# Transformer stack with retention, several attention kinds and mixture-of-experts layers

A Trainium2 kernel in Tile, and a series of changes to it. Each change is traced through the code, then its result is given.

The kernel keeps a 256-token activation `x` in SBUF and runs two blocks of layers over it, adding each layer's output back into `x`. Most weights arrive by DMA into `raw` tiles; `unit` splits the ones it loads into a high part copied on ScalarE and a remainder subtracted on VectorE, and TensorE accumulates the products in PSUM. In the first block the modulation columns are computed by closures: `mod` appends four steps per column to `self.queue`, and `spare` and `fill` pop them between other work by the counts in `PLAN0`, `PLAN1` and `MF`. Each second step leaves a closure in `self.finish` that writes half of the column. The tile framework tracks accesses to tiles and generates the semaphores and slot waits between engines, while the order in which the Python code issues writes and reads remains the author's task.

## The inputs

The reference program's inputs, by name, type and shape:

~~~text
x: float32 [1, 256, 1024]
c: float32 [1, 1024]
positions: int32 [1, 256]
a_norm_g: float32 [1, 1024]
a_w_in: float32 [1, 1024, 3088]
a_b_f: float32 [1, 16]
a_w_o: float32 [1, 1024, 1024]
kv_norm_g: float32 [1024]
kv_w_mod: float32 [1024, 2048]
kv_b_mod: float32 [2048]
kv_w_down: float32 [1024, 288]
kv_latent_g: float32 [256]
kv_w_up: float32 [256, 2048]
b_norm_g: float32 [1, 1024]
b_w_dq: float32 [1, 1024, 768]
b_q_norm_g: float32 [1, 768]
b_w_uq: float32 [1, 768, 1536]
b_w_o: float32 [1, 1024, 1024]
w_mod: float32 [2, 1024, 6144]
b_mod: float32 [2, 6144]
ffn_norm_g: float32 [2, 1024]
router_w: float32 [1024, 16]
router_bias: float32 [16]
exp_w_gate: float32 [2, 16, 1024, 512]
exp_w_up: float32 [2, 16, 1024, 512]
exp_w_down: float32 [2, 16, 512, 1024]
final_norm_g: float32 [1024]
rel_bias_2: float32 [32, 16]
norm1_2: float32 [4, 1024]
norm2_2: float32 [4, 1024]
w_up_2: float32 [4, 1024, 4096]
w_down_2: float32 [4, 4096, 1024]
ret_w_in_2: float32 [2, 1024, 6144]
ret_w_out_2: float32 [2, 2048, 1024]
moba_w_in_2: float32 [1, 1024, 3072]
moba_q_norm_2: float32 [1, 64]
moba_k_norm_2: float32 [1, 64]
moba_w_out_2: float32 [1, 1024, 1024]
diff_w_in_2: float32 [1, 1024, 3072]
diff_q_norm_2: float32 [1, 64]
diff_k_norm_2: float32 [1, 64]
diff_lambda_2: float32 [1, 4, 64]
diff_subln_2: float32 [1, 128]
diff_w_out_2: float32 [1, 1024, 1024]
~~~

## The kernel

This version passes the check below. Parts that the changes do not touch are left out, as marked.

~~~python
import math
from contextlib import ExitStack, contextmanager
import numpy as np
import concourse.bass as bass
import concourse.tile as tile
from concourse import mybir
from concourse._compat import with_exitstack
F32 = mybir.dt.float32
F32R = mybir.dt.float32r
BF = mybir.dt.bfloat16
I32 = mybir.dt.int32
AF = mybir.ActivationFunctionType
OP = mybir.AluOpType
AX = mybir.AxisListType
PSUM = bass.MemoryType.PSUM
D = 1024
S = 256
NT = S // 128
EPS = 1e-6
NEG = -1e30
UNIT = 2048
EARLY = 2
MF = {13: 2, 14: 2, 15: 4}
PLAN0 = [0,0,3,5,0,0,1,0,0,0,7,1,1,0,0,0,1,1,4,2]
PLAN1 = [0, 0, 0, 0, 5, 0, 0, 5, 0, 0, 5, 5]
ORDER = "aggsduusd"
def shape_constants():
    f = np.float32
    p = np.arange(128)
    ident = np.eye(128, dtype=f)
    inv = f(10000.0) ** (-np.arange(0, 256, 2, dtype=f) / f(256))
    ang = (np.arange(S, dtype=f)[:, None] * inv[None, :].astype(f)).astype(f)
    cos, sin = np.cos(ang).T.astype(f), np.sin(ang).T.astype(f)
    dec = np.zeros((128, 4, S), np.float64)
    rel = np.arange(S)[None, :] - p[:, None]
    for h in range(4):
        lg = math.log(1.0 - 2.0 ** (-5.0 - h))
        dec[:, h] = np.where(rel >= 0, np.exp(np.maximum(rel, 0) * lg), 0.0) / 16.0
    tri = (p[:, None] <= p[None, :]).astype(f)
    stri = (p[:, None] < p[None, :]).astype(f)
    causal = np.where(p[:, None] >= p[None, :], 0.0, NEG).astype(f)
    chunk = np.where(p[:, None] // 64 >= p[None, :] // 64, 0.0, NEG).astype(f)
    ret = np.concatenate([cos, sin, dec.reshape(128, -1).astype(f)], axis=1)
    slot = np.broadcast_to(np.arange(64, dtype=f), (128, 64))
    fold = np.concatenate([np.eye(64, dtype=f)] * 2, axis=0)
    first = np.concatenate([tri, stri, causal, chunk, slot, fold, (p % 64)[:, None].astype(f)], axis=1)
    j = np.arange(384)
    dist = np.maximum(255 - j, 0)
    nf = np.maximum(dist, 1).astype(f)
    large = 16 + (np.log(nf / f(16)) / f(math.log(64.0)) * f(16)).astype(np.int32)
    bucket = np.where(dist < 16, dist, np.minimum(large, 31))
    oh = (bucket[None, :] == np.arange(32)[:, None]).astype(f)
    fut = np.zeros((32, 384), f)
    fut[:16, 256:] = NEG
    inv16 = f(10000.0) ** (-np.arange(16, dtype=f) / f(16))
    rope = np.zeros((32, 16), f)
    rope[:] = inv16
    narrow = np.concatenate([oh, fut, rope], axis=1)
    sel = np.zeros((16, 16, 128), f)
    for h in range(16):
        sel[h, h] = 1.0
    return {"ident": ident, "ret": ret, "first": first, "narrow": narrow,
            "sel": sel.reshape(16, 2048)}
class Net:
    def __init__(self, ctx, tc, I, C, out):
        self.ctx, self.tc, self.nc, self.I, self.out = ctx, tc, tc.nc, I, out
        nc = self.nc
        e = ctx.enter_context
        self.ph = "pre"
        self.queue, self.plan = [], []
        self.finish = lambda: None
        self.one = e(tc.tile_pool(name="one", bufs=1))
        self.raw = e(tc.tile_pool(name="raw", bufs=5))
        self.hp = e(tc.tile_pool(name="hp", bufs=1))
        self.cm = e(tc.tile_pool(name="cm", bufs=2))
        self.sm = e(tc.tile_pool(name="sm", bufs=3))
        self.c = self.one.tile([128, 8], F32, name="c")
        nc.sync.dma_start(self.c, I["c"].rearrange("b (k p) -> p (b k)", p=128))
        self.ident = self.one.tile([128, 128], F32, name="ident")
        nc.sync.dma_start(self.ident, C["ident"])
        self.C = C
        self.x = self.one.tile([128, NT, D], F32, name="x")
    def bank(self, tag):
        return self.ps.tile([128, 512], F32, name="%s__%s_" % (tag, self.ph), tag=tag, bufs=self.banks[tag])
    def pacc(self):
        return self.bank("acc")
    def ppj(self):
        return self.bank("pj")
    def pat(self):
        return self.bank("at")
    def psc(self):
        return self.bank("sc")
    def load(self, ap, k, n):
        raw = self.raw.tile([128, UNIT], F32, name="raw", tag="raw")
        rv = raw[:, :k * n].rearrange("p (k n) -> p k n", k=k)
        self.nc.sync.dma_start(rv, ap)
        return rv
    def unit(self, ap, k, n):
        nc = self.nc
        r = self.load(ap, k, n).rearrange("p k n -> p (k n)")
        wh, wl = [], []
        step = max(1, self.part // n)
        for k0 in range(0, k, step):
            m = min(step, k - k0)
            h = self.hl.tile([128, self.part], F32R, name="wh", tag="wh")
            l = self.hl.tile([128, self.part], F32R, name="wl", tag="wl")
            p = r[:, k0 * n:(k0 + m) * n]
            nc.scalar.copy(h[:, :m * n], p)
            nc.vector.tensor_tensor(l[:, :m * n], p, h[:, :m * n].bitcast(F32), OP.subtract)
            wh += [h[:, i * n:i * n + n] for i in range(m)]
            wl += [l[:, i * n:i * n + n] for i in range(m)]
        return wh, wl
    def rows(self, w, k0, kn, c0, cn):
        return w[k0 * 128:(k0 + kn) * 128, c0:c0 + cn].rearrange("(k p) n -> p k n", p=128)
    def tok_mm(self, ps, hT, tok, unit, kn, k0, first, last):
        mm = self.nc.tensor.matmul
        hi, lo = hT
        wh, wl = unit
        t = slice(tok * 128, tok * 128 + 128)
        for k in range(kn):
            mm(ps, hi[:, k0 + k, t], wh[k], start=first and k == 0, stop=False)
            mm(ps, hi[:, k0 + k, t], wl[k], start=False, stop=False)
            mm(ps, lo[:, k0 + k, t], wh[k], start=False, stop=last and k == kn - 1)
    def feat_mm(self, ps, hT, unit, kn, c0, cn=128):
        mm = self.nc.tensor.matmul
        hi, lo = hT
        wh, wl = unit
        c = slice(c0, c0 + cn)
        for k in range(kn):
            mm(ps, wh[k][:, c], hi[:, k, :], start=k == 0, stop=False)
            mm(ps, wh[k][:, c], lo[:, k, :], start=False, stop=False)
            mm(ps, wl[k][:, c], hi[:, k, :], start=False, stop=k == kn - 1)
    def acc_mm(self, acc, aT, units, first, last):
        mm = self.nc.tensor.matmul
        hi, lo = aT
        n = len(units)
        for tok in range(NT):
            t = slice(tok * 128, tok * 128 + 128)
            for half in range(2):
                c = slice(half * 512, half * 512 + 512)
                ps = acc[tok][half]
                for u, (wh, wl) in enumerate(units):
                    for k in range(2):
                        s = hi[:, 2 * u + k, t]
                        mm(ps, s, wh[k][:, c], start=first and u == 0 and k == 0, stop=False)
                        mm(ps, s, wl[k][:, c], start=False, stop=False)
                        mm(ps, lo[:, 2 * u + k, t], wh[k][:, c], start=False,
                           stop=last and u == n - 1 and k == 1)
# ... lines 149 to 158 left out
    def new_hT(self, k=8, tag="hT"):
        hi = self.hp.tile([128, k, S], F32R, name="hTh", tag=tag + "h")
        lo = self.hp.tile([128, k, S], F32R, name="hTl", tag=tag + "l")
        return hi, lo
    def new_aT(self, k=4, bufs=2):
        hi = self.wk.tile([128, k, S], F32R, name="aTh", tag="aTh", bufs=bufs)
        lo = self.wk.tile([128, k, S], F32R, name="aTl", tag="aTl", bufs=bufs)
        return hi, lo
    @contextmanager
    def phase(self, name, **banks):
        self.ph = name.replace("_", "")
        self.banks = banks or dict(acc=4, pj=2, at=2)
        with self.tc.tile_pool(name=name, bufs=2, reuse_waits="tile") as p, \
                self.tc.tile_pool(name=name + "_ps", bufs=1, space=PSUM, reuse_waits="tile") as ps:
            self.wk, self.ps = p, ps
            yield
    def bcast_row(self, ap_row, n=D, tag="gb"):
        g = (self.gbs if tag == "gb" else self.wk).tile([128, n], F32, name="gb", tag=tag)
        self.nc.scalar.dma_start(g, bass.AP(tensor=ap_row.tensor, offset=ap_row.offset, ap=[[0, 128], [1, n]]))
        return g
    def rsqrt(self, v, n):
        nc = self.nc
        y = self.sm.tile([128, n], F32, name="rsy", tag="rsy%d" % n)
        a = self.sm.tile([128, n], F32, name="rsa", tag="rsa%d" % n)
        h = self.sm.tile([128, n], F32, name="rsh", tag="rsh%d" % n)
# ... lines 184 to 195 left out
    def rstd(self, srcs, n, scales=None):
# ... lines 197 to 199 left out
        ss = self.sm.tile([128, c, m], F32, name="ss", tag="ss%d_%d" % (c, m))
        for i, pieces in enumerate(srcs):
            for j, p in enumerate(pieces):
                junk = self.jk.tile([128, 512], F32, name="junk", tag="junk")
                w = p.shape[-1]
                nc.scalar.activation(junk[:, :w], p, AF.Square, accum_out=ss[:, i, j:j + 1])
        v = self.sm.tile([128, c], F32, name="var", tag="var%d" % c)
# ... lines 207 to 212 left out
    def prenorm(self, g_row):
# ... lines 214 to 216 left out
        for tok in range(NT):
            for half in range(2):
                c = slice(half * 512, half * 512 + 512)
                xg = self.cm.tile([128, 512], F32, name="xg", tag="xg")
# ... lines 221 to 223 left out
        return hT, r
    def add_x(self, acc, scale=None):
        nc, x = self.nc, self.x
        for tok in range(NT):
            for half in range(2):
                xs = x[:, tok, half * 512:half * 512 + 512]
                if scale is None:
                    nc.vector.tensor_tensor(xs, acc[tok][half], xs, OP.add)
                else:
                    nc.vector.scalar_tensor_tensor(xs, acc[tok][half], scale[:, tok:tok + 1], xs,
                                                   op0=OP.mult, op1=OP.add)
    def pipeline(self, proj, mix, out, n=4, lag=2):
        cur = proj(0)
        aTs = {}
        done = 0
        for g in range(n):
            aTs[g] = mix(g, *cur)
            if g + 1 < n:
                cur = proj(g + 1)
            last = g - lag if g + 1 < n else n - 2
            while done <= last:
                out(done, aTs.pop(done))
                done += 1
        out(n - 1, aTs.pop(n - 1))
    def heads(self, proj, mix, wo, gate=None):
        nc, x = self.nc, self.x
        aT = (self.wk.tile([128, 8, S], F32R, name="aTh", tag="aTh", bufs=1),
              self.wk.tile([128, 8, S], F32R, name="aTl", tag="aTl", bufs=1))
        def add(xs, ps, g):
            if gate is not None:
                t = self.cm.tile([128, 512], F32, name="xg", tag="xg").rearrange("p (t n) -> p t n", t=xs.shape[1])
# ... lines 255 to 282 left out
    def new_acc(self):
        return [[self.pacc() for _ in range(2)] for _ in range(NT)]
    def mlp(self, i):
        with self.phase("mlp%d" % i):
            self._mlp(i)
    def _mlp(self, i):
        nc = self.nc
        hT, r = self.prenorm(self.I["norm2_2"][i])
        r2 = self.sm.tile([128, NT], F32, name="r2", tag="r2")
# ... lines 292 to 294 left out
        def up(c):
            aT = self.new_aT()
            for j in range(2):
# ... lines 298 to 301 left out
                rl = self.wk.tile([128, 512], F32, name="rl", tag="rl")
# ... lines 303 to 309 left out
        def down(c, aT):
            us = [self.unit(self.rows(wd, c * 4 + 2 * j, 2, 0, 1024), 2, 1024) for j in range(2)]
            self.acc_mm(acc, aT, us, c == 0, c == 7)
        def up_tok():
            aT = self.new_aT()
            us = [self.unit(self.rows(wu, 0, 8, j * 256, 256), 8, 256) for j in range(2)]
            for tok in range(NT):
# ... lines 317 to 319 left out
                rl = self.wk.tile([128, 512], F32, name="rl", tag="rl")
# ... lines 321 to 330 left out
    def retention(self, i, j):
        with self.phase("ret%d" % i):
            self._retention(i, j)
    def _retention(self, i, j):
        nc = self.nc
        const = self.wk.tile([128, 1536], F32, name="rconst", tag="rconst", bufs=1)
# ... lines 337 to 342 left out
        def rotary(c0):
# ... lines 344 to 348 left out
            a = self.wk.tile([128, 2, S], F32, name="rota", tag="rota")
            b = self.wk.tile([128, 2, S], F32, name="rotb", tag="rotb")
            o = self.wk.tile([128, 2, S], F32, name="rot", tag="rot", bufs=4)
# ... lines 352 to 356 left out
        def proj(h):
            v = self.wk.tile([128, NT, 512], F32, name="rv", tag="rv")
            g = self.wk.tile([128, NT, 512], F32, name="rg", tag="rg")
# ... lines 360 to 372 left out
        def mix(h, q, k, v, g):
# ... lines 374 to 378 left out
            sd = self.wk.tile([128, 384], F32, name="sd", tag="sd")
# ... lines 380 to 384 left out
            for tok in range(NT):
                po = self.pat()
                nc.tensor.matmul(po, sd[:, tok * 128:tok * 128 + 128], v[:, 0], start=True, stop=tok == 0)
                if tok:
                    nc.tensor.matmul(po, sd[:, 256:384], v[:, 1], start=False, stop=True)
                rt = r[:, tok:tok + 1]
                ss = self.sm.tile([128, 1], F32, name="oss", tag="oss")
                junk = self.jk.tile([128, 512], F32, name="junk", tag="junk")
# ... lines 393 to 396 left out
                og = self.wk.tile([128, 512], F32, name="og", tag="og")
# ... lines 398 to 400 left out
        def out(h, aT):
            us = [self.unit(self.rows(wo, h * 4 + 2 * m, 2, 0, 1024), 2, 1024) for m in range(2)]
            self.acc_mm(acc, aT, us, h == 0, h == 3)
        self.pipeline(proj, mix, out)
        if i == 0:
            self.spread_bias()
        self.add_x(acc)
    def probs(self, q, k, bias, qb, scale=1.0):
        nc = self.nc
        nk = (qb + 1) * 128
        pss = [self.psc() for _ in range(2)]
        for m in range(2):
            for s in range(2):
                h = 2 * m + s
                nc.tensor.matmul(pss[s][:, m * nk:m * nk + nk], q(h)[:, qb * 128:qb * 128 + 128], k(h)[:, 0:nk],
                                 start=True, stop=True)
        out = []
        rs = self.sm.tile([128, 2, 2], F32, name="rs", tag="rs")
        for s in range(2):
            p = self.wk.tile([128, 2, nk], F32, name="p", tag="p%d" % qb)
            mx = self.sm.tile([128, 2], F32, name="m", tag="m")
            for m in range(2):
                nc.vector.tensor_tensor_reduce(p[:, m, :], pss[s][:, m * nk:m * nk + nk], bias(2 * m + s, qb), scale,
                                               -3e38, OP.add, OP.max, mx[:, m:m + 1])
            nc.vector.tensor_scalar(mx, mx, -1.0, None, op0=OP.mult)
            for m in range(2):
                nc.scalar.activation(p[:, m, :], p[:, m, :], AF.Exp, bias=mx[:, m:m + 1], accum_out=rs[:, m, s:s + 1])
            out.append(p)
        nc.vector.reciprocal(rs, rs)
        return out, rs
    def flip(self, blocks):
# ... lines 432 to 436 left out
        t = self.wk.tile([128, 512], F32, name="pT", tag="pT", bufs=2)
        nc.scalar.copy(t[:, :n * 128], pt[:, :n * 128])
        return [t[:, b * 128:b * 128 + 128] for b in range(n)]
    def attend(self, q, k, v, bias, qb, scale=1.0):
        nc = self.nc
        nb = qb + 1
        o = self.wk.tile([128, 256], F32, name="o", tag="o")
# ... lines 444 to 456 left out
    def make_bias(self):
        nc = self.nc
        n = self.mods.tile([32, 768], F32, name="narrow", tag="gate", bufs=1)
        nc.scalar.dma_start(n, self.C["narrow"][:, 0:768])
        self.dist = nc.dram_tensor("bias_by_distance", (16, 384), F32, kind="Internal").ap()
        self.bias = nc.dram_tensor("bias_rows", (16, 128, 385), F32, kind="Internal").ap()
        rb = self.b1.tile([32, 16], F32, name="rb", tag="rb")
# ... lines 464 to 466 left out
        r = self.b1.tile([16, 384], F32, name="bd", tag="bd")
        nc.vector.tensor_tensor(r, ps[:16, :384], n[:16, 384:768], OP.add)
        nc.scalar.dma_start(self.dist, r)
    def spread_bias(self):
        d = self.dist
        for g in range(4):
            self.nc.scalar.dma_start(self.bias[4 * g:4 * g + 4, :, 0:384],
                                     bass.AP(tensor=d.tensor, offset=d.offset + g * 4 * 384,
                                             ap=[[384, 4], [0, 128], [1, 384]]))
    def load_bias(self, g):
        t = self.wk.tile([128, 4, 256], F32, name="bias", tag="bias", bufs=3)
        self.nc.scalar.dma_start(t, bass.AP(tensor=self.bias.tensor, offset=self.bias.offset + g * 4 * 128 * 385 + 127,
                                            ap=[[384, 128], [128 * 385, 4], [1, 256]]))
        return t
    def head_gain(self, ap, factor):
        nc = self.nc
        g = self.sm.tile([128, 1], F32, name="hg", tag="hg")
# ... lines 484 to 488 left out
    def attn_layer(self, i, kind):
        with self.phase(kind, sc=4, pj=2, at=2):
            self._attn_layer(i, kind)
    def _attn_layer(self, i, kind):
# ... lines 493 to 497 left out
        if diff:
# ... lines 499 to 501 left out
            pr = self.wk.tile([128, 2, 64], F32, name="lpr", tag="lam")
            nc.vector.tensor_tensor(pr, lv[:, :, 0, :], lv[:, :, 1, :], OP.mult)
            l2 = self.sm.tile([128, 2], F32, name="l2", tag="l2")
            nc.vector.tensor_reduce(l2, pr, AX.X, OP.add)
            nc.scalar.activation(l2, l2, AF.Exp)
            nlam = self.sm.tile([128, 1], F32, name="nlam", tag="nlam")
# ... lines 508 to 512 left out
        def proj(g):
# ... lines 514 to 517 left out
            ss = self.sm.tile([128, NT, 8], F32, name="qss", tag="qss")
            pss = []
            for tok in range(NT):
# ... lines 521 to 523 left out
                sq = self.wk.tile([128, 512], F32, name="sq", tag="sq")
                nc.scalar.activation(sq, ps, AF.Square, scale=r[:, tok:tok + 1])
                nc.vector.tensor_reduce(ss[:, tok, :], sq.rearrange("p (h d) -> p h d", d=64), AX.X, OP.add)
                qk = self.wk.tile([128, 512], F32, name="qk", tag="qk", bufs=4)
# ... lines 528 to 531 left out
            qT = self.wk.tile([128, 2, S], F32, name="qT", tag="qT", bufs=3)
            kT = self.wk.tile([128, 2, S], F32, name="kT", tag="kT", bufs=3)
# ... lines 534 to 544 left out
            v = self.wk.tile([128, NT, 256], F32, name="v", tag="v", bufs=3)
# ... lines 546 to 550 left out
        def mix(g, aT, qT, kT, v, bias):
            def q(h):
                return qT[h % 2 * 64:h % 2 * 64 + 64, h // 2, :]
            def k(h):
                return kT[h % 2 * 64:h % 2 * 64 + 64, h // 2, :]
            def bq(h, qb):
                return bias[:, h, 128 - qb * 128:256]
            for qb in range(NT):
                nb = qb + 1
                if diff:
                    o = self.wk.tile([128, 256], F32, name="o", tag="o")
# ... lines 562 to 573 left out
                    ss = self.sm.tile([128, 2], F32, name="dss", tag="dss")
                    for dh in range(2):
                        junk = self.jk.tile([128, 512], F32, name="junk", tag="junk")
# ... lines 577 to 588 left out
    def prepare(self):
        nc, I = self.nc, self.I
        nc.scalar.activation(self.c, self.c, AF.Silu)
        rows = self.b1.tile([128, 2, 128], F32, name="vrows", tag="vrows")
# ... lines 593 to 604 left out
        self.cols = self.b1.tile([128, 2, 128], F32, name="vcols", tag="vcols")
# ... lines 606 to 610 left out
        f = self.b1.tile([128, 641], F32, name="first", tag="first")
# ... lines 612 to 614 left out
        self.identb = self.b1.tile([16, 16], BF, name="identb", tag="identb")
        nc.vector.tensor_copy(self.identb, self.ident[0:16, 0:16])
        self.ones = self.b1.tile([128, 128], F32, name="ones", tag="ones")
        nc.vector.memset(self.ones, 1.0)
    def rope(self):
        nc, I = self.nc, self.I
        pi = self.b1.tile([128, NT], I32, name="pi", tag="pi")
        nc.scalar.dma_start(pi, I["positions"].rearrange("b (t p) -> p (b t)", p=128))
        pf = self.b1.tile([128, NT], F32, name="pf", tag="pf")
        nc.vector.tensor_copy(pf, pi)
        inv = self.b1.tile([128, 16], F32, name="inv", tag="inv")
        nc.scalar.dma_start(inv, bass.AP(tensor=self.C["narrow"].tensor, offset=self.C["narrow"].offset + 768,
                                         ap=[[0, 128], [1, 16]]))
        ang = self.b1.tile([128, NT, 16], F32, name="ang", tag="ang")
        n = self.b1.tile([128, NT, 16], F32, name="angn", tag="angn")
# ... lines 630 to 632 left out
        nc.vector.tensor_scalar(n, ang, 1.0 / (2 * math.pi), big, op0=OP.mult, op1=OP.add)
        nc.vector.tensor_scalar(n, n, big, None, op0=OP.subtract)
        c1 = 6.28125
        c2 = float((np.array([2 * math.pi - c1], np.float32).view(np.uint32) & np.uint32(0xfffff000)).view(np.float32)[0])
# ... lines 637 to 639 left out
        s = self.b1.tile([128, NT, 16], F32, name="hs", tag="hs")
# ... lines 641 to 644 left out
        self.rc = self.b1.tile([128, NT, 2, 16], F32, name="rc", tag="rc")
        self.rsn = self.b1.tile([128, NT, 2, 16], F32, name="rsn", tag="rsn")
# ... lines 647 to 649 left out
        nc.vector.tensor_scalar(self.rc, self.rc, 1.0, None, op0=OP.add)
    def column(self, name, k0):
        j, at = self.col[name]
        return self.cols[:, j, at + k0 // 128:at + k0 // 128 + 8]
    def mod(self, w, c0, bias, gain=None):
        nc = self.nc
        self.nmod += 1
        col = self.b1.tile([128, 8], F32, name="mod", tag="mod%d" % self.nmod)
        spot = {}
        def step(u):
            half = u // 2
            r = self.load(self.rows(w, u % 2 * 4, 4, c0 + half * 512, 512), 4, 512)
            if u % 2 == 0:
                spot["acc"] = self.mods.tile([128, 512], F32, name="macc", tag="macc")
            acc = spot["acc"]
            for k in range(4):
                kk = u % 2 * 4 + k
                if kk == 0:
                    i = nc.vector.tensor_scalar(acc, r[:, k, :], self.c[:, 0:1], None, op0=OP.mult)
                else:
                    i = nc.vector.scalar_tensor_tensor(acc, r[:, k, :], self.c[:, kk:kk + 1], acc, op0=OP.mult,
                                                       op1=OP.add)
            with self.tc.issue_after(i.ins):
                self.finish()
            if u % 2:
                self.finish = lambda: total(acc, slice(4 * half, 4 * half + 4))
        def total(acc, c):
            self.finish = lambda: None
            ps = self.pat()
            for f in range(4):
                nc.tensor.matmul(ps[:, f:f + 1], acc[:, f * 128:f * 128 + 128], self.ones[:, 0:1], start=True, stop=True)
            self.mark = nc.vector.tensor_tensor(col[:, c], ps[:, 0:4], bias[:, c], OP.add).ins
            if gain is not None:
                nc.vector.scalar_tensor_tensor(col[:, c], col[:, c], 1.0, gain[:, c], op0=OP.add, op1=OP.mult)
        self.queue += [lambda u=u: step(u) for u in range(4)]
        return col
    def gate(self, col):
        nc = self.nc
        self.finish()
        ps = self.pat()
        nc.tensor.transpose(ps[0:8, 0:128], col, self.ident)
        row = self.b1.tile([8, 128], F32, name="mrow", tag="mrow")
        nc.vector.tensor_copy(row, ps[0:8, 0:128])
        g = self.mods.tile([128, D], F32, name="gate", tag="gate", bufs=1)
        for half in range(2):
            ps = self.pat()
            for k in range(4):
                kk = half * 4 + k
                nc.tensor.matmul(ps[:, k * 128:k * 128 + 128], self.ident[0:8, kk:kk + 1].to_broadcast([8, 128]), row,
                                 start=True, stop=True)
            nc.scalar.copy(g[:, half * 512:half * 512 + 512], ps)
        return g
    def spare(self):
        self.fill(self.plan.pop(0) if self.plan else 0)
    def fill(self, n=None):
        for _ in range(len(self.queue) if n is None else min(n, len(self.queue))):
            self.queue.pop(0)()
        if not self.queue:
            self.finish()
    def split_mod(self, hi, lo, ps, A, SH, k, both=False):
        nc = self.nc
        t = self.mods.tile([128, S], F32, name="hm", tag="hm", bufs=3)
# ... lines 712 to 719 left out
    def modnorm(self, A, SH, diag=None):
        nc, x = self.nc, self.x
        self.finish()
        if diag is None:
            r = self.rstd([[x[:, tok, 0:512], x[:, tok, 512:1024]] for tok in range(NT)], D)
            diag = self.b1.tile([128, NT, 128], F32, name="diag", tag="diag")
# ... lines 726 to 737 left out
    def add_gated(self, acc, G):
        nc, x = self.nc, self.x
        for tok in range(NT):
            for half in range(2):
                c = slice(half * 512, half * 512 + 512)
                t = self.cm.tile([128, 512], F32, name="xg", tag="xg")
                nc.vector.tensor_tensor(t, acc[tok][half], G[:, c], OP.mult)
                nc.vector.tensor_tensor(x[:, tok, c], x[:, tok, c], t, OP.add)
    def forgetting(self, A, SH, G):
        with self.phase("fgt", sc=4, pj=2, at=2):
            self._forgetting(A, SH, G)
    def _forgetting(self, A, SH, G):
# ... lines 750 to 752 left out
        wf = self.wk.tile([128, 8, 16], F32, name="wf", tag="wf", bufs=1)
        nc.scalar.dma_start(wf, self.rows(w, 0, 8, 3072, 16))
        bf = self.bcast_row(I["a_b_f"][0], 16, tag="bf")
        lf = self.wk.tile([128, NT, 16], F32, name="lf", tag="lf", bufs=1)
# ... lines 757 to 762 left out
        z = self.wk.tile([128, NT, 16], F32, name="z", tag="z", bufs=1)
# ... lines 764 to 769 left out
        ncum = self.wk.tile([16, S], F32, name="ncum", tag="ncum", bufs=1)
# ... lines 771 to 775 left out
        def proj(g):
            b0 = self.wk.tile([128, 4, 128], F32, name="b0", tag="b0")
            b1 = self.wk.tile([128, 4, S], F32, name="b1", tag="b1")
# ... lines 779 to 790 left out
            qT = self.wk.tile([128, 2, S], F32, name="qT", tag="qT")
            kT = self.wk.tile([128, 2, S], F32, name="kT", tag="kT")
# ... lines 793 to 800 left out
            v = self.wk.tile([128, NT, 256], F32, name="v", tag="v")
# ... lines 802 to 806 left out
            return qT, kT, v, b0, b1
        def mix(g, aT, qT, kT, v, b0, b1):
            for qb in range(NT):
                o = self.attend(lambda h: qT[h % 2 * 64:h % 2 * 64 + 64, h // 2, :],
# ... lines 811 to 815 left out
    def turn(self, dst, src, cos, sin, shape):
        nc = self.nc
        a = self.wk.tile([128, 4, 2, 16], F32, name="ta", tag="ta")
        b = self.wk.tile([128, 4, 2, 16], F32, name="tb", tag="tb")
# ... lines 820 to 825 left out
    def latent(self, kvA, kvSH, A, SH, G):
        with self.tc.tile_pool(name="lat", bufs=1, reuse_waits="tile") as keep:
# ... lines 828 to 831 left out
    def _latents(self, keep, kvA, kvSH, A, SH):
        nc, I = self.nc, self.I
        hT, diag = self.modnorm(kvA, kvSH)
        ckvT = (keep.tile([128, 2, S], F32R, name="ckh", tag="ckh"),
                keep.tile([128, 2, S], F32R, name="ckl", tag="ckl"))
        lg = self.bcast_row(I["kv_latent_g"], 256, tag="lg")
        us = [self.unit(self.rows(I["kv_w_down"], 4 * m, 4, 0, 288), 4, 288) for m in range(2)]
        kr = keep.tile([128, NT, 2, 16], F32, name="kr", tag="kr", bufs=1)
        cks = []
        for tok in range(NT):
# ... lines 842 to 844 left out
            ck = self.wk.tile([128, 288], F32, name="ck", tag="ck")
            nc.scalar.copy(ck, ps[:, :288])
            cks.append(ck)
            xg = self.cm.tile([128, 512], F32, name="xg", tag="xg")
# ... lines 849 to 858 left out
        for tok in range(NT):
# ... lines 860 to 862 left out
            cq = self.wk.tile([128, 768], F32, name="cq", tag="cq")
# ... lines 864 to 877 left out
    def _latent_heads(self, cqT, ckvT, rq, rkv, kr, G):
        nc, I = self.nc, self.I
        wuq, wup, wo = I["b_w_uq"][0], I["kv_w_up"], I["b_w_o"][0]
        mask = self.wk.tile([128, S], F32, name="lmask", tag="lmask", bufs=1)
        nc.vector.memset(mask[:, 0:128], 0.0)
        nc.vector.tensor_copy(mask[:, 128:256], self.chunk)
        def proj(g):
            uq = [self.unit(self.rows(wuq, 3 * m, 3, g * 384, 384), 3, 384) for m in range(2)]
            qT = self.wk.tile([96, 4, S], F32, name="qT", tag="qT")
            kT = self.wk.tile([96, 4, S], F32, name="kT", tag="kT")
            v = self.wk.tile([128, NT, 4, 64], F32, name="v", tag="v")
            def finish(src, dst, tok):
                pt = self.pat()
                for h in range(4):
                    nc.tensor.transpose(pt[0:96, h * 128:h * 128 + 128], src[:, h, :], self.ident)
                nc.scalar.copy(dst[:, :, tok * 128:tok * 128 + 128],
                               pt[0:96, :].rearrange("p (h t) -> p h t", h=4))
            for tok in range(NT):
# ... lines 896 to 898 left out
                qs = self.wk.tile([128, 4, 96], F32, name="qs", tag="qs")
# ... lines 900 to 906 left out
            for tok in range(NT):
# ... lines 908 to 910 left out
                ks = self.wk.tile([128, 4, 96], F32, name="qs", tag="qs")
# ... lines 912 to 918 left out
        def mix(g, aT, qT, kT, v):
            for qb in range(NT):
                o = self.attend(lambda h: qT[:, h, :], lambda h: kT[:, h, :], lambda kb, h: v[:, kb, h, :],
                                lambda h, qb: mask[:, 128 - qb * 128:256], qb, scale=96 ** -0.5)
                self.to_T(o, aT, 2 * g, qb, n=2)
        self.heads(proj, mix, wo, G)
    CAP = 64
    def route(self, outer, r, rwA, rb, rsh):
        nc, x = self.nc, self.x
        xT = outer.tile([128, 8, 512], F32, name="xT", tag="xgt")[:, :, 0:S]
        lg = self.wk.tile([128, NT, 16], F32, name="lg", tag="lg", bufs=1)
# ... lines 930 to 944 left out
        def t(name, *shape):
            return self.wk.tile([128, *shape], F32, name=name, tag=name, bufs=1)
# ... lines 947 to 979 left out
    def router(self, layer, A, SH):
        nc, I = self.nc, self.I
        rw = self.b1.tile([128, 8, 16], F32, name="rw", tag="rw")
        nc.scalar.dma_start(rw, self.rows(I["router_w"], 0, 8, 0, 16))
        rb = self.b1.tile([128, 16], F32, name="rb1", tag="rb1")
        v = I["router_bias"]
        nc.scalar.dma_start(rb, bass.AP(tensor=v.tensor, offset=v.offset, ap=[[0, 128], [1, 16]]))
        rwA = self.b1.tile([128, 8, 16], F32, name="rwA", tag="rwA")
        nc.vector.tensor_tensor(rwA, rw, A[:, :, None].to_broadcast([128, 8, 16]), OP.mult)
        rsh = self.b1.tile([128, 16], F32, name="rsh", tag="rsh")
# ... lines 990 to 993 left out
        return rwA, rb, rsh
    def moe(self, layer, A, SH, G, router):
        nc = self.nc
        hh, hl = [t.rearrange("p k t -> p (k t)").rearrange("p (t d) -> p t d", t=NT) for t in self.new_hT()]
        with self.phase("moe%d" % layer):
            over, most, G = self._moe(layer, A, SH, G, router, hh, hl)
            n = nc.values_load(most, min_val=0, max_val=S)
        with self.tc.If(n > self.CAP):
            with self.phase("over%d" % layer):
                self._overflow(layer, A, SH, G, hh, hl, over)
    def _moe(self, layer, A, SH, G, router, hh, hl):
        nc, I, x = self.nc, self.I, self.x
        CAP = self.CAP
# ... lines 1007 to 1009 left out
        self.wk = pre.enter_context(self.tc.tile_pool(name="moe_route", bufs=2, reuse_waits="tile"))
        wg, wu, wd = I["exp_w_gate"][layer], I["exp_w_up"][layer], I["exp_w_down"][layer]
        warm = self.sm.tile([128, 1], F32, name="warm", tag="warm")
# ... lines 1013 to 1028 left out
        comb = outer.tile([128, NT, 16], F32, name="combk", tag="combk", bufs=1)
        nc.vector.tensor_copy(comb, comb_)
        most = self.sm.tile([1, 1], I32, name="most", tag="most", bufs=2)
        nc.vector.tensor_reduce(most, ps[0:1, 32:48], AX.X, OP.max)
        pos = outer.tile([128, NT, 16], F32, name="pos", tag="pos", bufs=1)
# ... lines 1034 to 1036 left out
        over = self.sm.tile([128, NT, 16], F32, name="over", tag="over", bufs=2)
# ... lines 1038 to 1041 left out
        posT = outer.tile([16, S], BF, name="posT", tag="posT", bufs=1)
# ... lines 1043 to 1046 left out
        def gather(g, bank=self.pat):
            oh = self.wk.tile([128, NT, 4, CAP], F32R, name="oh", tag="oh", bufs=1)
            xg = self.wk.tile([128, 8, 4, 2 * CAP], F32R, name="xgt", tag="xgt")
            back = self.wk.tile([128, 4, S], F32R, name="back", tag="back")
            cs = self.wk.tile([128, 4], F32, name="cs", tag="cs")
# ... lines 1052 to 1077 left out
            for e in range(4):
                for s in range(2):
                    for tok in range(NT):
                        mm(ps[s * CAP:s * CAP + CAP, e:e + 1], oh[:, tok, e, :].bitcast(F32),
                           comb[:, tok, 4 * g + e:4 * g + e + 1], start=tok == 0, stop=tok == 1)
            nc.vector.tensor_copy(cs, ps[:, 0:4])
        def up(e, w, res, units=()):
            xg = sent[e // 4][0]
            ps = self.ppj()
            for m in range(2):
                wh, wl = units[m] if m < len(units) else self.unit(self.rows(w[e], 4 * m, 4, 0, 512), 4, 512)
                for k in range(4):
                    mm(ps, xg[:, 4 * m + k, e % 4, :], wh[k], start=m == 0 and k == 0, stop=False)
                    mm(ps, xg[:, 4 * m + k, e % 4, :], wl[k], start=False, stop=m == 1 and k == 3)
                if m == 0:
                    yield
            t = self.wk.tile([128, 512], F32, name="gu", tag="gu", bufs=3)
            nc.scalar.copy(t, ps)
            res.append(t)
            yield
        def act(e, gu):
            ps = self.pat()
            pv = ps.rearrange("p (j f c) -> p j f c", j=2, f=4)
            for j in range(2):
                for f in range(4):
                    mm(pv[:, j, f, :], gu[j][:, f * 128:f * 128 + 128], self.fold, start=True, stop=True)
            sg = self.wk.tile([128, 4, CAP], F32, name="sg", tag="sg")
            nc.scalar.activation(sg, pv[:, 0], AF.Silu)
            nc.vector.tensor_tensor(sg, pv[:, 1], sg, OP.mult)
            a = self.wk.tile([128, 2, 2, CAP], F32R, name="a", tag="a")
            nc.scalar.copy(a[:, :, 0, :], sg[:, 0:2, :])
            nc.vector.tensor_tensor(a[:, :, 1, :], sg[:, 0:2, :], a[:, :, 0, :].bitcast(F32), OP.subtract)
            return a.rearrange("p f s c -> p f (s c)"), sg
        def down(e, av):
            av, sg = av
            _, back, cs = sent[e // 4]
            wh, wl = self.unit(self.rows(wd[e], 0, 2, 0, 1024), 2, 1024)
            wf = self.load(self.rows(wd[e], 2, 2, 0, 1024), 2, 1024)
            for half in range(2):
                c = slice(half * 512, half * 512 + 512)
                ps = self.pat()
                mm(ps, av[:, 0, :], wh[0][:, c], start=True, stop=False)
                for k in range(2):
                    mm(ps[0:CAP, :], sg[:, 2 + k, :], wf[:, k, c], start=False, stop=False)
                mm(ps, av[:, 0, :], wl[0][:, c], start=False, stop=False)
                mm(ps, av[:, 1, :], wh[1][:, c], start=False, stop=False)
                mm(ps, av[:, 1, :], wl[1][:, c], start=False, stop=True)
                dh = self.wk.tile([128, 512], F32R, name="dh", tag="dh")
                dl = self.wk.tile([128, 512], F32R, name="dl", tag="dl")
                w1 = cs[:, e % 4:e % 4 + 1]
                nc.scalar.mul(dh, ps, w1)
                nc.vector.scalar_tensor_tensor(dl, ps, w1, dh.bitcast(F32), op0=OP.mult, op1=OP.subtract)
                for tok in range(NT):
                    b = back[:, e % 4, tok * 128:tok * 128 + 128]
                    mm(acc[tok][half], b, dh, start=e == 0, stop=False)
                    mm(acc[tok][half], b, dl, start=False, stop=e == 15)
                yield
        sent = []
        steps = gather(0, self.pacc)
        last = next(steps)
        with self.tc.issue_after(last.ins):
            for _ in steps:
                pass
# ... lines 1141 to 1143 left out
            for _ in up(0, wu, cur):
                pass
        acc = self.new_acc()
        for e in range(16):
            if e % 4 == 0 and e < 12:
                steps = gather(e // 4 + 1)
            nxt = []
# ... lines 1151 to 1153 left out
            for o in ORDER:
                if o == "a":
                    parts["d"] = down(e, act(e, cur))
                else:
                    next(parts[o], None)
            if e == 14:
                G = self.gate(G)
            self.fill(MF.get(e, 0))
            cur = nxt
        self.add_gated(acc, G)
        return over, most, G
    def _overflow(self, layer, A, SH, G, hh, hl, over):
        nc, I, x = self.nc, self.I, self.x
        hT = (self.wk.tile([128, 8, S], F32R, name="oTh", tag="oTh", bufs=1),
              self.wk.tile([128, 8, S], F32R, name="oTl", tag="oTl", bufs=1))
        for k in range(8):
            ps = self.pat()
            for tok in range(NT):
                for j, src in enumerate((hh, hl)):
                    nc.tensor.matmul(ps[:, tok * 128:tok * 128 + 128], src[:, tok, k * 128:k * 128 + 128].bitcast(F32),
                                     self.ident, start=j == 0, stop=j == 1)
            self.split_mod(hT[0][:, k, :], hT[1][:, k, :], ps[:, 0:256], A, SH, k)
        cols = nc.dram_tensor("over_%d" % layer, (16, 128, NT), F32, kind="Internal").ap()
        for tok in range(NT):
            nc.sync.dma_start(cols[:, :, tok].rearrange("e p -> p e"), over[:, tok, :])
        keep = self.raw, self.hl, self.part
        one = ExitStack()
        self.raw = self.hl = one.enter_context(self.tc.tile_pool(name="over_w%d" % layer, bufs=1))
        self.part = UNIT
        wg, wu, wd = I["exp_w_gate"][layer], I["exp_w_up"][layer], I["exp_w_down"][layer]
        with self.tc.For_i(0, 16, 1) as e:
            col = self.wk.tile([128, NT], F32, name="col", tag="col", bufs=1)
            nc.sync.dma_start(col, cols[bass.ds(e, 1)].rearrange("o p t -> p (o t)"))
            def rows(w, k0, kn, c0, cn):
                v = w[bass.ds(e, 1), k0 * 128:(k0 + kn) * 128, c0:c0 + cn]
                return v.rearrange("o (k p) n -> p (o k) n", p=128)
            aT = self.new_aT(4, 1)
            for j in range(2):
# ... lines 1192 to 1198 left out
                sg = self.wk.tile([128, 512], F32, name="sg", tag="sg", bufs=1)
                nc.scalar.activation(sg, res[0], AF.Silu)
                nc.vector.tensor_tensor(sg, res[1], sg, OP.mult)
                h = aT[0][:, 2 * j:2 * j + 2, :].rearrange("p k t -> p (k t)")
                nc.scalar.copy(h, sg)
                nc.vector.tensor_tensor(aT[1][:, 2 * j:2 * j + 2, :].rearrange("p k t -> p (k t)"), sg,
                                        h.bitcast(F32), OP.subtract)
            acc = self.new_acc()
            us = [self.unit(rows(wd, 2 * j, 2, 0, 1024), 2, 1024) for j in range(2)]
            self.acc_mm(acc, aT, us, True, True)
            for tok in range(NT):
                for half in range(2):
                    c = slice(half * 512, half * 512 + 512)
                    t = self.wk.tile([128, 512], F32, name="ot", tag="ot", bufs=1)
                    nc.vector.scalar_tensor_tensor(t, acc[tok][half], col[:, tok:tok + 1], G[:, c], op0=OP.mult,
                                                   op1=OP.mult)
                    nc.vector.tensor_tensor(x[:, tok, c], x[:, tok, c], t, OP.add)
        one.close()
        self.raw, self.hl, self.part = keep
    def final_norm(self):
        nc, x = self.nc, self.x
# ... lines 1220 to 1223 left out
    def first_block(self):
        I = self.I
        with self.tc.tile_pool(name="hl1", bufs=6) as self.hl, self.tc.tile_pool(name="b1", bufs=1) as b1, \
                self.tc.tile_pool(name="mods", bufs=2) as mods, self.tc.tile_pool(name="jk1", bufs=1) as self.jk:
            self.b1, self.mods = b1, mods
            self.part = UNIT // 2
            self.queue, self.plan = [], []
            self.finish = lambda: None
            self.nmod = 0
            self.plan = list(PLAN0)
            def layer(i, j, gain=None):
                return self.mod(I["w_mod"][i], j * D, self.column("b_mod", (6 * i + j) * D), gain)
            with self.phase("start"):
                self.prepare()
                ffn = [self.column("ffn_norm_g", i * D) for i in range(2)]
                SH = layer(0, 0)
                A = layer(0, 1, self.column("a_norm_g", 0))
                self.queue = [self.queue[i] for i in (0, 1, 4, 5, 2, 3, 6, 7)]
                self.fill()
                self.make_bias()
                self.finish()
            def rope():
                with self.tc.issue_after(self.mark):
                    self.rope()
            def router(i):
                self.finish()
                spot.append(self.router(i, A1, SH1))
            G = layer(0, 2)
            SH1 = layer(0, 3)
            A1 = layer(0, 4, gain=ffn[0])
            self.queue.append(lambda: router(0))
            spot = []
            self.queue.append(rope)
            G1 = layer(0, 5)
            kSH = self.mod(I["kv_w_mod"], 0, self.column("kv_b_mod", 0))
            kA = self.mod(I["kv_w_mod"], D, self.column("kv_b_mod", D), self.column("kv_norm_g", 0))
            self.forgetting(A, SH, G)
            if getattr(self, 'stop', 0) == 'mix0':
                return
            SH = layer(1, 0)
            A = layer(1, 1, gain=self.column("b_norm_g", 0))
            self.moe(0, A1, SH1, G1, spot[0])
            if getattr(self, 'stop', 0) == 'moe0':
                return
            G = layer(1, 2)
            SH1 = layer(1, 3)
            A1 = layer(1, 4, gain=ffn[1])
            self.queue.append(lambda: router(1))
            G1 = layer(1, 5)
            self.plan = list(PLAN1)
            self.latent(kA, kSH, A, SH, G)
            if getattr(self, 'stop', 0) == 'mix1':
                return
            self.moe(1, A1, SH1, G1, spot[1])
            if getattr(self, 'stop', 0) == 'moe1':
                return
            with self.phase('fin'), self.tc.tile_pool(name="gbf", bufs=1) as self.gbs:
                self.final_norm()
    def second_block(self):
        with self.tc.tile_pool(name="hl2", bufs=3) as self.hl, \
                self.tc.tile_pool(name="gbs", bufs=2) as self.gbs, self.tc.tile_pool(name="jk2", bufs=1) as self.jk:
# ... lines 1285 to 1288 left out
            self.mlp(1)
            self.attn_layer(2, "diff")
            self.mlp(2)
            self.retention(3, 1)
            self.mlp(3)
    def load_x(self, ap):
        self.nc.scalar.dma_start(self.x, ap.rearrange("b (t p) d -> p (b t) d", p=128))
    def store_x(self):
        self.nc.sync.dma_start(self.out.rearrange("b (t p) d -> p (b t) d", p=128), self.x)
@with_exitstack
def kernel_body(ctx, tc, I, C, out):
    net = Net(ctx, tc, I, C, out)
    net.load_x(I["x"])
    net.first_block()
    net.second_block()
    net.store_x()
def kernel(**inputs):
# ... lines 1306 to 1309 left out
    def take(name, a):
        a = np.ascontiguousarray(a)
        arrays[f"in_{name}_dram"] = a
        return nc.dram_tensor(f"in_{name}_dram", a.shape, mybir.dt.from_np(a.dtype), kind="ExternalInput").ap()
    I = {name: take(name, a) for name, a in inputs.items()}
    C = {name: take("const_" + name, a) for name, a in shape_constants().items()}
    out = nc.dram_tensor("out_0_dram", (1, S, D), F32, kind="ExternalOutput").ap()
# ... lines 1317 to 1321 left out
~~~

## The check

Each version is built for the chip and then run in the instruction-level simulator with its race detector on. The run must end, and the outputs must be finite and agree with the reference within bounds. A version can fail by a data race (a PSUM bank conflict among them), a semaphore race, a deadlock, NaN or inf, wrong values, a read of memory that it has not written, or a refusal by the build. The simulator fills memory that was never written with NaN and refuses most reads of bytes that still belong to an earlier tile. Tile gives a tile its slot at its first write; tiles of one tag take their slots in the order in which the code first writes them, while other ready work may be reordered; a deadlock over slots is found when the kernel is built.

## Change 1, to the kernel above

~~~diff
--- before.py
+++ after.py
@@ -19,9 +19,13 @@
 EPS = 1e-6
 NEG = -1e30
 UNIT = 2048
+RAW = 5
+PEM = ()
+SPL=range(0,1000,3)
+HL = 6
 EARLY = 2
 MF = {13: 2, 14: 2, 15: 4}
-PLAN0 = [0,0,3,5,0,0,1,0,0,0,7,1,1,0,0,0,1,1,4,2]
+PLAN0=[0,0,3,5,0,0,1,0,0,0,7,1,1,0,0,0,1,1,4,2]
 PLAN1 = [0, 0, 0, 0, 5, 0, 0, 5, 0, 0, 5, 5]
 ORDER = "aggsduusd"
 def shape_constants():
@@ -67,10 +71,11 @@
         nc = self.nc
         e = ctx.enter_context
         self.ph = "pre"
+        self.nu = 0
         self.queue, self.plan = [], []
         self.finish = lambda: None
         self.one = e(tc.tile_pool(name="one", bufs=1))
-        self.raw = e(tc.tile_pool(name="raw", bufs=5))
+        self.raw = e(tc.tile_pool(name="raw", bufs=RAW))
         self.hp = e(tc.tile_pool(name="hp", bufs=1))
         self.cm = e(tc.tile_pool(name="cm", bufs=2))
         self.sm = e(tc.tile_pool(name="sm", bufs=3))
@@ -106,7 +111,9 @@
             l = self.hl.tile([128, self.part], F32R, name="wl", tag="wl")
             p = r[:, k0 * n:(k0 + m) * n]
             nc.scalar.copy(h[:, :m * n], p)
-            nc.vector.tensor_tensor(l[:, :m * n], p, h[:, :m * n].bitcast(F32), OP.subtract)
+            self.nu += 1
+            eng = nc.gpsimd if self.nu in SPL else nc.vector
+            eng.tensor_tensor(l[:, :m * n], p, h[:, :m * n].bitcast(F32), OP.subtract)
             wh += [h[:, i * n:i * n + n] for i in range(m)]
             wl += [l[:, i * n:i * n + n] for i in range(m)]
         return wh, wl
@@ -655,6 +662,7 @@
         nc = self.nc
         self.nmod += 1
         col = self.b1.tile([128, 8], F32, name="mod", tag="mod%d" % self.nmod)
+        eng = nc.gpsimd if self.nmod in PEM else nc.vector
         spot = {}
         def step(u):
             half = u // 2
@@ -665,9 +673,9 @@
             for k in range(4):
                 kk = u % 2 * 4 + k
                 if kk == 0:
-                    i = nc.vector.tensor_scalar(acc, r[:, k, :], self.c[:, 0:1], None, op0=OP.mult)
+                    i = eng.tensor_scalar(acc, r[:, k, :], self.c[:, 0:1], None, op0=OP.mult)
                 else:
-                    i = nc.vector.scalar_tensor_tensor(acc, r[:, k, :], self.c[:, kk:kk + 1], acc, op0=OP.mult,
+                    i = eng.scalar_tensor_tensor(acc, r[:, k, :], self.c[:, kk:kk + 1], acc, op0=OP.mult,
                                                        op1=OP.add)
             with self.tc.issue_after(i.ins):
                 self.finish()
@@ -1223,7 +1231,7 @@
             nc.vector.scalar_tensor_tensor(x[:, tok], x[:, tok], r[:, tok:tok + 1], gb, op0=OP.mult, op1=OP.mult)
     def first_block(self):
         I = self.I
-        with self.tc.tile_pool(name="hl1", bufs=6) as self.hl, self.tc.tile_pool(name="b1", bufs=1) as b1, \
+        with self.tc.tile_pool(name="hl1", bufs=HL) as self.hl, self.tc.tile_pool(name="b1", bufs=1) as b1, \
                 self.tc.tile_pool(name="mods", bufs=2) as mods, self.tc.tile_pool(name="jk1", bufs=1) as self.jk:
             self.b1, self.mods = b1, mods
             self.part = UNIT // 2
~~~

The change issues the `wl` subtraction in `unit` on `nc.gpsimd` whenever the counter `self.nu` is in `SPL`, picks an engine by `PEM` in `mod`, and names pool sizes `RAW` and `HL`. Two things are to be checked: whether every operand of the moved `tensor_tensor` is in SBUF and ordered after the `wh` copy, and whether `mod` keeps its accumulation and `issue_after` order with `PEM` empty.

`unit` takes `p` from a `raw` tile and `h` and `l` from `self.hl`. Both pools are opened without `space=PSUM`, so all three operands are in SBUF, and the Trainium skill's PSUM page, which bars GpSimd from PSUM, is respected. `SPL` holds 0, 3, 6 up to 999, so every third split in that range goes to `nc.gpsimd`. That instruction reads `p`, written by a DMA, and `h`, written by `nc.scalar.copy`; matmuls read `l`. All are tracked tiles, so waits for the copy, for the matmuls and for slot reuse are generated for the engine that was chosen.

In `mod`, `PEM = ()` makes `eng` equal to `nc.vector` for every `nmod`. For each half, `kk == 0` starts `acc` with `tensor_scalar`, and `kk` 1 to 7 add onto it over two steps, on one engine. `i` is still the last VectorE instruction, so `issue_after(i.ins)` places the VectorE work of `total` behind it. `RAW` is 5 and `HL` is 6, equal to the literals they replace.

Verdict: it passes the check.

Result: the version passed the check.

## Change 2, to the kernel above

~~~diff
--- before.py
+++ after.py
@@ -402,8 +402,6 @@
             us = [self.unit(self.rows(wo, h * 4 + 2 * m, 2, 0, 1024), 2, 1024) for m in range(2)]
             self.acc_mm(acc, aT, us, h == 0, h == 3)
         self.pipeline(proj, mix, out)
-        if i == 0:
-            self.spread_bias()
         self.add_x(acc)
     def probs(self, q, k, bias, qb, scale=1.0):
         nc = self.nc
~~~

The change removes from `_retention` the conditional call of `spread_bias` that stood between `self.pipeline(proj, mix, out)` and `self.add_x(acc)`. Two things are to be checked: whether `add_x` in `_retention` needs nothing that the removed call issued, and whether every element of `self.bias` that `load_bias` reads has been written by an earlier DMA.

`add_x(acc)` is called with `scale` left at `None`, so each of its four VectorE additions reads `acc[tok][half]` from PSUM and a slice of `x`, and writes that slice. `spread_bias` issued DMAs from `self.dist` to `self.bias` in DRAM. They share no buffer with `add_x`, so the first place holds.

`make_bias` creates `bias_rows` as an `Internal` DRAM tensor but sends its result only to `self.dist`, in `nc.scalar.dma_start(self.dist, r)`. The copy into `self.bias[4 * g:4 * g + 4, :, 0:384]`, four heads per DMA, is the body of `spread_bias`, and the removed line was the call that ran it.

`load_bias` starts at offset 127 and steps 384 through rows of 385, so partition p, element c reads row p, column 127 - p + c. With p up to 127 and c up to 255 this spans columns 0 to 382, all inside the range that `spread_bias` would have filled. The whole source, 128 × 4 × 256 elements, is unwritten memory, so the DMA for the `bias` tile reads NaN.

Verdict: it produces NaN or inf.

Result: the version produced NaN or inf.

~~~text
NonfiniteError: bias_rows has 131072 nan elements, 100%
~~~

## Change 3, to the kernel above

~~~diff
--- before.py
+++ after.py
@@ -19,9 +19,14 @@
 EPS = 1e-6
 NEG = -1e30
 UNIT = 2048
+RAW = 5
+SPL = {'fgt': (1, 0), 'latpre': (1, 0), 'moe0': (10, 2, 7), 'moe1': (10, 2, 7), 'moba': (1, 0), 'diff': (1, 0)}
+HL = 6
 EARLY = 2
-MF = {13: 2, 14: 2, 15: 4}
-PLAN0 = [0,0,3,5,0,0,1,0,0,0,7,1,1,0,0,0,1,1,4,2]
+DF = False
+MF = {13: 2, 14: 2}
+LEFT = [99, 0]
+PLAN0 = [2, 2, 2, 0, 0, 1, 2, 1, 1, 3, 2, 1, 1, 0, 1, 1, 0, 3, 1, 2]
 PLAN1 = [0, 0, 0, 0, 5, 0, 0, 5, 0, 0, 5, 5]
 ORDER = "aggsduusd"
 def shape_constants():
@@ -1104,15 +1109,19 @@
             sg = self.wk.tile([128, 4, CAP], F32, name="sg", tag="sg")
             nc.scalar.activation(sg, pv[:, 0], AF.Silu)
             nc.vector.tensor_tensor(sg, pv[:, 1], sg, OP.mult)
-            a = self.wk.tile([128, 2, 2, CAP], F32R, name="a", tag="a")
-            nc.scalar.copy(a[:, :, 0, :], sg[:, 0:2, :])
-            nc.vector.tensor_tensor(a[:, :, 1, :], sg[:, 0:2, :], a[:, :, 0, :].bitcast(F32), OP.subtract)
+            m = 4 if DF else 2
+            a = self.wk.tile([128, m, 2, CAP], F32R, name="a", tag="a")
+            nc.scalar.copy(a[:, :, 0, :], sg[:, 0:m, :])
+            nc.vector.tensor_tensor(a[:, :, 1, :], sg[:, 0:m, :], a[:, :, 0, :].bitcast(F32), OP.subtract)
             return a.rearrange("p f s c -> p f (s c)"), sg
         def down(e, av):
             av, sg = av
             _, back, cs = sent[e // 4]
             wh, wl = self.unit(self.rows(wd[e], 0, 2, 0, 1024), 2, 1024)
-            wf = self.load(self.rows(wd[e], 2, 2, 0, 1024), 2, 1024)
+            if DF:
+                whb, wlb = self.unit(self.rows(wd[e], 2, 2, 0, 1024), 2, 1024)
+            else:
+                wf = self.load(self.rows(wd[e], 2, 2, 0, 1024), 2, 1024)
             for half in range(2):
                 c = slice(half * 512, half * 512 + 512)
                 ps = self.pat()
@@ -1159,6 +1168,8 @@
             if e == 14:
                 G = self.gate(G)
             self.fill(MF.get(e, 0))
+            if e == 15:
+                self.fill(LEFT[layer])
             cur = nxt
         self.add_gated(acc, G)
         return over, most, G
@@ -1223,7 +1234,7 @@
             nc.vector.scalar_tensor_tensor(x[:, tok], x[:, tok], r[:, tok:tok + 1], gb, op0=OP.mult, op1=OP.mult)
     def first_block(self):
         I = self.I
-        with self.tc.tile_pool(name="hl1", bufs=6) as self.hl, self.tc.tile_pool(name="b1", bufs=1) as b1, \
+        with self.tc.tile_pool(name="hl1", bufs=HL) as self.hl, self.tc.tile_pool(name="b1", bufs=1) as b1, \
                 self.tc.tile_pool(name="mods", bufs=2) as mods, self.tc.tile_pool(name="jk1", bufs=1) as self.jk:
             self.b1, self.mods = b1, mods
             self.part = UNIT // 2
@@ -1257,11 +1268,12 @@
             G1 = layer(0, 5)
             kSH = self.mod(I["kv_w_mod"], 0, self.column("kv_b_mod", 0))
             kA = self.mod(I["kv_w_mod"], D, self.column("kv_b_mod", D), self.column("kv_norm_g", 0))
+            SH2 = layer(1, 0)
+            A2 = layer(1, 1, gain=self.column("b_norm_g", 0))
             self.forgetting(A, SH, G)
             if getattr(self, 'stop', 0) == 'mix0':
                 return
-            SH = layer(1, 0)
-            A = layer(1, 1, gain=self.column("b_norm_g", 0))
+            SH, A = SH2, A2
             self.moe(0, A1, SH1, G1, spot[0])
             if getattr(self, 'stop', 0) == 'moe0':
                 return
~~~

The change queues `SH2` and `A2` before `forgetting`, alters `PLAN0` and `MF`, adds a `LEFT` fill at expert 15, and adds a partial `DF` path with `DF` false. Two things are to be checked: whether `act` and `down` with `DF` false issue the same operations on `a` and `wf` as before, and whether all steps of `SH2` and `A2` have run before `latent` reads them.

With `DF = False`, `m` is 2, so `a` keeps the shape `[128, 2, 2, CAP]`, and the copy and the subtraction cover `sg[:, 0:2, :]`. `down` takes the `else` branch and loads `wf` through `self.load`. Its matmul `mm(ps[0:CAP, :], sg[:, 2 + k, :], wf[:, k, c], ...)` is not in the diff, so every product finds the operand it names.

Before `forgetting` the queue now holds 34 closures: the 26 for `G`, `SH1`, `A1`, `router(0)`, `rope`, `G1`, `kSH` and `kA`, then four for `SH2` and four for `A2`. The new `PLAN0` sums to 26; its second entry completes the steps of `G` and its tenth brings the count to 14, past `router(0)` at position 13, each earlier than in the kernel above. In `moe(0, ...)`, `MF` pops two at expert 13 and two at expert 14, which are the four steps of `SH2`. At expert 15, `LEFT[0]` is 99, and `fill` takes `min(n, len(self.queue))`, here 4: all of `A2`.

The queue is then empty, so `fill` calls `self.finish()` and `total` writes the last half of `A2`. `layer(1, 2)` and `latent` come after `moe` returns, so both columns are whole when read.

Verdict: it passes the check.

Result: the version passed the check.

## Change 4, on top of change 3

~~~diff
--- before.py
+++ after.py
@@ -72,6 +72,7 @@
         nc = self.nc
         e = ctx.enter_context
         self.ph = "pre"
+        self.nu = 0
         self.queue, self.plan = [], []
         self.finish = lambda: None
         self.one = e(tc.tile_pool(name="one", bufs=1))
@@ -111,7 +112,10 @@
             l = self.hl.tile([128, self.part], F32R, name="wl", tag="wl")
             p = r[:, k0 * n:(k0 + m) * n]
             nc.scalar.copy(h[:, :m * n], p)
-            nc.vector.tensor_tensor(l[:, :m * n], p, h[:, :m * n].bitcast(F32), OP.subtract)
+            self.nu += 1
+            sh = SPL.get(self.ph, ())
+            eng = nc.gpsimd if sh and self.nu % sh[0] in sh[1:] else nc.vector
+            eng.tensor_tensor(l[:, :m * n], p, h[:, :m * n].bitcast(F32), OP.subtract)
             wh += [h[:, i * n:i * n + n] for i in range(m)]
             wl += [l[:, i * n:i * n + n] for i in range(m)]
         return wh, wl
@@ -1127,7 +1131,11 @@
                 ps = self.pat()
                 mm(ps, av[:, 0, :], wh[0][:, c], start=True, stop=False)
                 for k in range(2):
-                    mm(ps[0:CAP, :], sg[:, 2 + k, :], wf[:, k, c], start=False, stop=False)
+                    if DF:
+                        mm(ps, av[:, 2 + k, :], whb[k][:, c], start=False, stop=False)
+                        mm(ps, av[:, 2 + k, :], wlb[k][:, c], start=False, stop=False)
+                    else:
+                        mm(ps[0:CAP, :], sg[:, 2 + k, :], wf[:, k, c], start=False, stop=False)
                 mm(ps, av[:, 0, :], wl[0][:, c], start=False, stop=False)
                 mm(ps, av[:, 1, :], wh[1][:, c], start=False, stop=False)
                 mm(ps, av[:, 1, :], wl[1][:, c], start=False, stop=True)
~~~

The change selects `nc.gpsimd` for the `wl` subtraction by phase through `SPL` and `self.nu`, and adds a `DF` branch to the matmuls of `down`. Two things are to be checked: whether the `wl` tiles written on `nc.gpsimd` are ordered against the `wh` copy, their matmuls and slot reuse, and whether `down` with `DF` false accumulates the same products into `ps` without reading `whb` or `wlb`.

The subtraction reads `p`, filled by a DMA, and `h`, filled by `nc.scalar.copy`, and writes `l`; the tiles come from SBUF pools. With `SPL`, phase `fgt` sends every split to `nc.gpsimd`, `moe0` sends those with `self.nu % 10` equal to 2 or 7, and the `over` phases, absent from `SPL`, stay on VectorE. The Trainium skill's GPSIMD page warns about one Pool instruction reading another core's output without a wait. Here the inputs come from DMA and ScalarE, and the output goes to TensorE. The edges to the copy and to the matmuls each join accesses to one tracked tile and get their waits, and the slot's next writer, which writes another tile, waits for the earlier tile's last use.

In `down`, `DF` is false, so `whb` and `wlb` are neither bound nor evaluated. Each half issues six matmuls: one with `start=True` over all 128 rows of `ps`, two with `wf` into `ps[0:CAP, :]`, and three more. The first sets the written-bits of all 512 columns, so the other five add, as the skill's PSUM page states for matmuls without `first_mm`. The products in `ps` are complete.

Verdict: it passes the check.

Result: the version passed the check.
